# A change to a kernel

A Trainium2 kernel in raw Bass. Each change is traced through the code before it is run; then its result is given, and at the end why.

## The inputs

From the reference program:

~~~python
D_MODEL = 1024
BATCH = 1
SEQ = 256
DEPTH = 2
ATTN_HEADS = 8
ATTN_HEAD_DIM = 64
ATTN_WIDTH = ATTN_HEADS * ATTN_HEAD_DIM
IDX_HEADS = 4
IDX_HEAD_DIM = 64
MAX_TOPK = 256
Q_BLOCK = 128
HGRN_HEADS = 4
HGRN_KEY_DIM = 128
HGRN_VAL_DIM = 128
HGRN_F_WIDTH = HGRN_HEADS * HGRN_KEY_DIM
HGRN_WIDTH = HGRN_HEADS * HGRN_VAL_DIM
HGRN_CHUNK = 64
D_FF = -(-8 * D_MODEL // (3 * 256)) * 256
ROPE_THETA = 10000.0
EPS = 1e-6
IN_WIDTHS = (ATTN_WIDTH, ATTN_WIDTH, ATTN_WIDTH,
             IDX_HEADS * IDX_HEAD_DIM, IDX_HEAD_DIM, IDX_HEADS,
             HGRN_F_WIDTH, HGRN_F_WIDTH, HGRN_WIDTH, HGRN_WIDTH,
             D_MODEL, D_MODEL)
D_IN = sum(IN_WIDTHS)
DEPTH_2 = 1
D_MIX = D_MODEL
ATTN_WIDTH_2 = D_MIX // 2
HEAD_DIM = 64
N_HEADS = ATTN_WIDTH_2 // HEAD_DIM
CONV_WIDTH = D_MIX - ATTN_WIDTH_2
CONV_GROUPS = CONV_WIDTH // HEAD_DIM
CONV_K = 31
D_IN_2 = 3 * ATTN_WIDTH_2 + N_HEADS + 2 * CONV_WIDTH
D_FF_2 = int(math.ceil((8 * D_MODEL / 3) / 256) * 256)
def setup_inputs(seed=0):
    out = dict(first_inputs(seed))
    for name, value in second_inputs(seed + 1).items():
        if name != "x":
            out[name + "_2"] = value
    return out
def setup_inputs(seed=0):
    import zlib
    import numpy as np
    out = dict(_drawn_inputs(seed))
    spreads = {}
    factors = {'norm_mix': 4.07,
     'norm_ffn': 4.4,
     'q_norm': 8.0,
     'k_norm': 8.0,
     'hgrn_norm': 8.0,
     'hgrn_lower_bound': 6.234,
     'conv_b_2': 64.0,
     'conv_ln_g_2': 37.312,
     'conv_ln_b_2': 200.0,
     'mix_pre_g_2': 13.019,
     'mix_post_g_2': 34.224,
     'ffn_pre_g_2': 27.312,
     'ffn_post_g_2': 36.6,
     'ada_b_2': 4.0}
    for name, (base, spread) in spreads.items():
        noise = np.random.default_rng([zlib.crc32(name.encode()), seed]).standard_normal(out[name].shape)
        drawn = base * np.exp(spread * noise) if base else spread * noise
        out[name] = __import__('jax').numpy.asarray(drawn.astype(out[name].dtype))
    for name, factor in factors.items():
        out[name] = (out[name] * factor).astype(out[name].dtype)
    return out
~~~

## The kernel

This version passes the check below. Parts that the changes do not touch are left out, as marked.

~~~python
import math
from contextlib import ExitStack
import numpy as np
import concourse.bass as bass
from concourse import mybir
F32 = mybir.dt.float32
F32R = mybir.dt.float32r
I32 = mybir.dt.int32
U8 = mybir.dt.uint8
ALU = mybir.AluOpType
ACT = mybir.ActivationFunctionType
AX = mybir.AxisListType.X
P = 128
D = 1024
T = 256
NT = T // P
KC = D // P
DH = 64
# ... lines 19 to 21 left out
RH = 4
# ... lines 23 to 25 left out
CONV_K = 31
SCALE = DH ** -0.5
# ... lines 28 to 31 left out
RAW = 6
SPL = 3
UC = 256
COLS = {}
# ... lines 36 to 38 left out
    COLS[_name] = (sum(n for _, n in COLS.values()), _n)
NPAR = sum(n for _, n in COLS.values())
# ... lines 41 to 46 left out
PADW = T + CONV_K - 1
# ... lines 48 to 55 left out
def plan_units():
    units = []
    for b in range(2):
        units += [("tm", b, "iq", W_IQ, UC), ("tm", b, "ikw", W_IK, IKW)]
        for name, w, kind, n in (("aq", W_AQ, "tm", 2), ("ak", W_AK, "tm", 2), ("av", W_AV, "tm", 2),
                                 ("hf", W_HF, "fm", 2), ("hq", W_HQ, "fm", 2), ("hg", W_HG, "fm", 2),
                                 ("ga", W_GA, "fm", 4), ("gb", W_GB, "fm", 4), ("hi", W_HI, "tm", 2)):
            units += [(kind, b, name + str(j), w + UC * j, UC) for j in range(n)]
        units += [("merge", b, j, UC * j, UC) for j in range(4)]
        units += [("out", b, j, UC * j, UC) for j in range(4)]
        units += ffn_units(b)
    for name, w, kind in (("gate0", V_GATE, "fm"), ("val0", V_VAL, "fm"),
                          ("gate1", V_GATE + UC, "fm"), ("val1", V_VAL + UC, "fm"), ("f", V_F, "fm"),
                          ("q0", V_Q, "fm"), ("q1", V_Q + UC, "fm"), ("k0", V_K, "fm"), ("k1", V_K + UC, "fm"),
                          ("v0", V_V, "tm"), ("v1", V_V + UC, "tm")):
        units.append((kind, 2, name, w, UC if name != "f" else P))
    units += [("out", 2, j, UC * j, UC) for j in range(4)]
    units += ffn_units(2)
    return units
UNITS = plan_units()
# ... lines 76 to 82 stand in the diff
    for m in range(len(UNITS)):
        for _ in range(groups.get(m, 0)):
            loads.append(("ada", n_ada))
            n_ada += 1
        loads.append(("unit", m))
    return loads, {x: n for n, x in enumerate(loads)}
def dmas_of(load):
    return 2 if load[0] == "unit" and UNITS[load[1]][0] == "merge" else 1
LOADS, LOAD_OF = plan_raw()
LANDED = []
for _n, _x in enumerate(LOADS):
    LANDED.append((LANDED[_n - RAW] if _n >= RAW else 0) + 16 * dmas_of(_x))
# ... lines 95 to 101 left out
def plan_banks():
    count, bank, last, out = {"act": 0, "dve": 0, "gu": 0}, 0, {}, []
# ... lines 104 to 118 left out
def build(nc, a, out):
    base = (nc.sbuf_base + 31) // 32 * 32
    def at(name, shape, dt, off_kb):
        return nc.alloc_sbuf_tensor_at(name, shape, dt, offset=base + int(off_kb * 1024))[:]
    raw = [at(f"raw{i}", [P, 2048], F32, 8 * i) for i in range(RAW)]
# ... lines 124 to 152 left out
    mdec = [at("decay0", [P, RH, T], F32, 163), at("decay1", [P, RH, T], F32, 120),
# ... lines 154 to 162 left out
    ga = at("gate_a", [P, KC, T], F32, 183)
    gb = at("gate_b", [P, KC, T], F32, 191)
# ... lines 165 to 170 left out
    mskf = at("level_masks_in", [P, len(LEVELS) * P], F32, 191)
    sg = [at(f"silu_g{i}", [P, 512], F32, 183 + 2 * i) for i in range(2)]
    gu = at("gu", [P, 512], F32, 187)
    gu_h = [at(f"gu_hi{i}", [P, 2, T], F32R, 189 + 2 * i) for i in range(2)]
    gu_l = [at(f"gu_lo{i}", [P, 2, T], F32R, 193 + 2 * i) for i in range(2)]
    upad = at("conv_in", [P, 4, PADW], F32, 183)
    cv = at("conv_acc", [P, 4, T], F32, 188)
    sgate = at("conv_gate", [P, 2, T], F32, 192)
    lfa = at("f_abs", [8, T], F32, 152)
    lfm = at("f_min", [8, T], F32, 153)
    cumn = at("cum_f", [P, T], F32, 154)
    y2 = at("y2", [P, KC, T], F32, 159)
    ytmp = at("y2_term", [P, 2, T], F32, 167)
# ... lines 184 to 188 left out
    par = small("params", [P, NPAR])
# ... lines 190 to 192 left out
    ones = small("ones", [P, P])
# ... lines 194 to 204 left out
    cact = small("c_act", [P, KC])
# ... lines 206 to 212 left out
    def pc(name, i=0, n=1):
        o = COLS[name][0] + i
        return par[:, o:o + n]
    S = [nc.alloc_psum_tensor(f"stream{i}", [P, 512], F32)[:] for i in range(4)]
    A = [nc.alloc_psum_tensor(f"steps{i}", [P, 512], F32)[:] for i in range(4)]
    sem = nc.alloc_semaphore
    class Event:
        def __init__(self, name, n=1):
            self.sem, self.n, self.seen = sem(name), n, 0
        def at(self, b, i=0):
            return self.sem, b * self.n + i + 1
        def upto(self, b):
            return self.sem, (b + 1) * self.n
    class Lane:
        def __init__(self, name):
            self.sem, self.count, self.last = sem(name), 0, None
        def step(self):
            self.count += 1
            self.last = (self.sem, self.count)
            return self.sem, 1
        def mark(self, event):
            event.seen += 1
            self.last = (event.sem, event.seen)
# ... lines 236 to 242 stand in the diff
    rope_arg, rope_trig, lb_exp, lb_set, lb_max = (Event(n) for n in ("rope_arg", "rope_trig", "lb_exp", "lb_set", "lb_max"))
    n_sq, n_ms, n_rs, n_hn, n_hi, n_lo = (Event(n, k) for n, k in (
        ("norm_squares", 4), ("norm_sum", 1), ("norm_rstd", 1), ("norm_out", 4), ("norm_hi", 4), ("norm_lo", 4)))
    p_sq, p_ms, p_rs = Event("post_squares", 4), Event("post_sum"), Event("post_rstd")
    x_new = Event("x_updated", 4)
    y_copied = Event("y2_copied", 4)
    x2_new = Event("x2_updated", 4)
    ada_out = Event("ada_evacuated")
    gains_set = Event("gains_set")
    i_rot, i_t, iT_set = Event("index_rotated", 2), Event("index_transposed", 2), Event("index_T_set", 2)
    s_mm, s_relu, s_used, s_sel = (Event(n, k) for n, k in (
        ("score_products", 2), ("score_relu", 2), ("relu_used", 2), ("selected", 2)))
    qk_sq, qk_ss, qk_rs, qk_rot, qk_t, qkT_set = (Event(n, k) for n, k in (
        ("qk_squares", 2), ("qk_sums", 2), ("qk_rstd", 2), ("qk_rotated", 2), ("qk_transposed", 4), ("qkT_set", 4)))
    a_lg, a_mx, a_ex, a_pt, a_pte, a_pv, a_y, a_yt, a_hi, a_lo = (Event(n, k) for n, k in (
        ("logits", 8), ("row_max_set", 2), ("probs_set", 2), ("probs_transposed", 6), ("probsT_set", 6),
        ("attended", 2), ("y_scaled", 2), ("y_transposed", 2), ("ya_hi_set", 2), ("ya_lo_set", 2)))
    r_lf, r_k, r_dif, r_exp, r_m, r_lv, r_o, r_sq, r_var, r_rs, r_y, r_hi, r_lo, r_free = (
        Event(n, k) for n, k in (
            ("log_forget", 1), ("keys_set", 1), ("decay_arg", 8), ("decay_exp", 8), ("decayed", 8),
# ... lines 263 to 274 stand in the diff
        return UNITS[m][2]
    def unit(b, name):
        return next(m for m, u in enumerate(UNITS) if u[1] == b and u[2] == name and u[0] in ("tm", "fm"))
    def ncols(m):
        return {"down": UC, "merge": UC}.get(UNITS[m][0], UNITS[m][4])
    def bank(m, i=0):
        return S[BANKS[m][0][i]]
    def evacuated(m):
        return evac[evac_engine(UNITS[m])], BANKS[m][2]
# ... lines 284 to 291 left out
    def load(sp, n):
        what, i = LOADS[n]
        slot, done = raw[n % RAW], landed[n % RAW]
        if n >= RAW:
            kind, j = LOADS[n - RAW]
            sp.wait_ge(split_lo if kind == "unit" else ada_done, j + 1)
# ... lines 298 to 306 left out
        elif kind == "down":
            src = a["w_ffn_out"][b] if b < 2 else a["w_ffn_out_2"][0]
            sp.dma_start(slot.rearrange("p (k n) -> p k n", n=D),
                         src.rearrange("(k p) n -> p k n", p=P)[:, 2 * name:2 * name + 2, :]).then_inc(done, 16)
        else:
            src = {"tm": "w_in", "fm": "w_in", "out": "w_out", "gate": "w_ffn_in", "up": "w_ffn_in"}[kind]
            if b == 2:
                src = {"w_in": "w_in_2", "w_out": "w_o_2", "w_ffn_in": "w_ffn_in_2"}[src]
# ... lines 315 to 317 left out
    block = ctx.enter_context(nc.Block())
    @block.sync
    def _(sp):
        sp.dma_start(xT, a["x"].rearrange("(c p) t -> p c t", p=P)).then_inc(x_in, 16)
        for n in range(len(LOADS)):
            load(sp, n)
        for j in range(4):
            sp.wait_ge(*x2_new.at(1, j))
            sp.dma_start(out.rearrange("(c p) t -> p c t", p=P)[:, 2 * j:2 * j + 2, :],
                         xT[:, 2 * j:2 * j + 2, :]).then_inc(out_done, 16)
        sp.wait_ge(out_done, 64)
    @block.tensor
    def _(pe):
        cur = [0]
        ada = [0, 0]
# ... lines 333 to 336 left out
        def stream(count, before=None):
            for _ in range(count):
                m = cur[0]
                cur[0] += 1
                kind, b, name, _, _ = UNITS[m]
# ... lines 342 to 355 left out
                if kind == "tm":
                    for t in range(NT):
                        ts = slice(P * t, P * t + P)
                        for k in range(KC):
# ... lines 360 to 363 left out
                            mm = pe.matmul(dst, hh[:, k, ts], lo[:, k, :], start=False, stop=k == KC - 1)
                elif kind == "merge":
                    for half, (x_h, x_l) in enumerate(((ya_h, ya_l), (yh_h, yh_l))):
                        ready(4 * half)
                        for n in range(2):
                            for k in range(4):
                                ws = (slice(None), 4 * half + k, slice(P * n, P * n + P))
                                mm = three(bank(m, half)[:, T * n:T * n + T], hi[ws], lo[ws], x_h[:, k, :],
                                           x_l[:, k, :], k == 0, k == 3)
                elif kind == "down":
# ... lines 374 to 376 left out
                    for n in range(KC):
                        for k in range(2):
                            ws = (slice(None), k, slice(P * n, P * n + P))
                            mm = three(A[n // 2][:, T * (n % 2):T * (n % 2) + T], hi[ws], lo[ws], g_h[:, k, :],
                                       g_l[:, k, :], name == 0 and k == 0 and n % 2 == 0,
                                       name == FS - 1 and k == 1)
                else:
                    for n in range(w // P):
                        for k in range(KC):
# ... lines 386 to 388 left out
                            if kind == "out" and b == 2:
                                x_h, x_l, kk = (ya_h, ya_l, k) if k < 4 else (yh_h, yh_l, k - 4)
                            mm = three(bank(m)[:, T * n:T * n + T], hi[ws], lo[ws], x_h[:, kk, :], x_l[:, kk, :],
# ... lines 392 to 410 stand in the diff
        def norm_sum(ni):
            for k in range(KC):
                if k % 2 == 0:
                    pe.wait_ge(*n_sq.at(ni, k // 2))
                mm = pe.matmul(A[0][:, 0:T], ones, hn[:, k, :], start=k == 0, stop=k == KC - 1)
            mm.then_inc(n_ms.sem, 1)
        def post_sum(i):
            for k in range(KC):
                if k % 2 == 0:
                    pe.wait_ge(*p_sq.at(i, k // 2))
                mm = pe.matmul(A[0][:, 0:T], ones, hn[:, k, :], start=k == 0, stop=k == KC - 1)
            mm.then_inc(p_ms.sem, 1)
        def normed(ni):
            return {2 * j: [n_lo.at(ni, j)] for j in range(4)}
        def transposes(dst_banks, src, ev, chunks):
            for c in range(chunks):
                for t in range(NT):
                    mm = pe.transpose(dst_banks[c // 2][:, T * (c % 2) + P * t:T * (c % 2) + P * t + P],
                                      src[:, t, P * c:P * c + P], ident)
                if c % 2 == 1 or chunks == 1:
                    mm.then_inc(ev.sem, 1)
        def attend(b, qt, free):
            n_s = P * (qt + 1)
            qs = slice(P * qt, P * qt + P)
            for x in free:
                pe.wait_ge(*x)
            for n, h in enumerate(HEAD_ORDER):
                o = DH * (h % 2)
                dst = logit_bank(h)[:, 0:n_s]
                mm = pe.matmul(dst, qT[o:o + DH, h // 2, qs], kT[o:o + DH, h // 2, 0:n_s], start=True, stop=b < 2)
                if b == 2:
                    mm = pe.matmul(dst, ident[o:o + 8, o + h:o + h + 1].broadcast_to([8, P]), cumn[o:o + 8, 0:n_s],
                                   start=False, stop=True)
                if n % 2:
                    mm.then_inc(a_lg.sem, 1)
            yield
            pe.wait_ge(*a_ex.at(b, qt))
            n_t = 0
            for h in range(H):
                for s in range(qt + 1):
                    mm = pe.transpose(A[n_t // 4][:, P * (n_t % 4):P * (n_t % 4) + P], pr[:, h, P * s:P * s + P], ident)
                    n_t += 1
                    if n_t % 4 == 0:
                        mm.then_inc(a_pt.sem, 1)
            yield
            pv = A[2] if qt == 0 else A[0]
            for h in range(H):
                if h % (4 // (qt + 1)) == 0:
                    pe.wait_ge(*a_pte.at(b, (0, 2)[qt] + h // (4 // (qt + 1))))
                for s in range(qt + 1):
                    mm = pe.matmul(pv[:, DH * h:DH * h + DH], prT[:, h, s, :], v[:, s, DH * h:DH * h + DH],
                                   start=s == 0, stop=s == qt)
            mm.then_inc(a_pv.sem, 1)
            yield
            pe.wait_ge(*a_y.at(b, qt))
            dst = A[3] if qt == 0 else A[1]
            for c in range(4):
                mm = pe.transpose(dst[:, P * c:P * c + P], ytm[:, qt, P * c:P * c + P], ident)
            mm.then_inc(a_yt.sem, 1)
            yield
        def feed_forward(b, extra):
            stream(1, extra)
            stream(1)
            pe.wait_ge(*ada_out.at(0, (0, 2, 3)[b]))
            stream(3 * FS - 2)
        def mixer(b):
# ... lines 477 to 483 stand in the diff
                pe.wait_ge(*ada_out.at(0, 1))
            transposes([A[1]], iq, i_t, 2)
            pe.wait_ge(*i_rot.at(b, 1))
            for t in range(NT):
                mm = pe.transpose(A[2][:, P * t:P * t + P], ikr[:, t, :], ident)
            mm.then_inc(i_t.sem, 1)
            stream(1)
            pe.wait_ge(*iT_set.upto(b))
            for qt in range(NT):
# ... lines 493 to 496 left out
                for h in range(IH):
                    rows = slice(DH * (h % 2), DH * (h % 2) + DH)
                    mm = pe.matmul(banks[h % 2][:, T * (h // 2):T * (h // 2) + n_s],
                                   iqT[rows, h // 2, P * qt:P * qt + P], ikT[rows, 0:n_s], start=True, stop=True)
                mm.then_inc(s_mm.sem, 1)
# ... lines 502 to 510 left out
            first = attend(b, 0, [qkT_set.upto(b)])
# ... lines 512 to 515 left out
            pe.wait_ge(*evacuated(unit(b, "av1")))
            next(first)
            stream(1)
            next(first)
            second = attend(b, 1, [a_lo.at(b, 0)])
            next(second)
            stream(1)
            next(second)
            stream(1)
            next(second)
            stream(1)
            next(second)
            pe.wait_ge(*r_k.at(b))
            pe.wait_ge(*evacuated(unit(b, "hq1")))
            pe.wait_ge(*a_lo.at(b, 1))
            for t in range(NT):
                for c in range(RH):
# ... lines 533 to 538 stand in the diff
                if i:
                    pe.wait_ge(*(r_diag.upto(b) if i == 1 else r_free.at(b, 2 * (i - 2) + 1)))
                m = mdec[i % 3]
                for t in range(NT):
                    for c in range(RH):
# ... lines 544 to 550 stand in the diff
                mm = pe.matmul(A[0][:, P * c:P * c + P], mdec[7 % 3][:, c, 0:P], mdec[7 % 3][:, c, P:T],
                               start=True, stop=True)
            mm.then_inc(r_lv.sem, 1)
            pe.wait_ge(*r_free.upto(b))
            pe.wait_ge(*evacuated(unit(b, "hi1")))
            for c in range(RH):
# ... lines 557 to 559 left out
                mm = pe.matmul(dst[:, P:T], v[:, 1, P * c:P * c + P], AT1[:, c, :], start=False, stop=True,
                               skip_group_check=True)
                if c % 2:
                    mm.then_inc(r_o.sem, 1)
            for i in range(2):
                pe.wait_ge(*r_sq.at(b, i))
                pe.matmul(A[i][:, :], ones, scr[:, 2 * i:2 * i + 2, :].rearrange("p c t -> p (c t)"), start=True,
                          stop=True).then_inc(r_var.sem, 1)
            stream(1, {0: [a_lo.upto(b)], 4: [r_lo.at(b)]})
            stream(3)
# ... lines 570 to 585 stand in the diff
        next(first)
        next(first)
        second = attend(2, 1, [a_lo.at(2, 0)])
# ... lines 589 to 597 stand in the diff
        for k in range(4):
            mm = pe.matmul(A[1][:, 0:T], ones, scr[:, k, :], start=k == 0, stop=k == 3)
        mm.then_inc(c_var.sem, 1)
        stream(1, {0: [a_lo.upto(2)], 4: [c_lo.at(0)]})
        stream(3)
# ... lines 603 to 606 left out
    @block.scalar
    def _(act):
        lane = Lane("act_lane")
        cur = [0]
        act.dma_start(par, a["params"]).then_inc(par_in, 16)
        act.dma_start(con, a["consts"]).then_inc(par_in, 16)
        act.dma_start(posi, a["positions"]).then_inc(par_in, 16)
        act.dma_start(mskf, a["masks"]).then_inc(par_in, 16)
        act.dma_start(gqk.rearrange("p l i d -> p (l i d)"), a["gqk"]).then_inc(par_in, 16)
        def f(out_, in_, func, **kw):
            return act.activation(out_, in_, func, **kw)
        def split(m):
            if m >= len(UNITS):
                return
            ld = LOAD_OF[("unit", m)]
            act.wait_ge(landed[ld % RAW], LANDED[ld])
# ... lines 623 to 626 left out
        def tick(n=1):
            for _ in range(n):
                cur[0] += 1
                split(cur[0] - 1 + SPL)
        def here():
            return cur[0] - 1
        def emptied():
            lane.last = (evac["act"], BANKS[here()][2])
            return evac["act"], 1
        def unit_in(m=None):
            act.wait_ge(unit_done, (here() if m is None else m) + 1)
        def b2(m):
            return bank(m).rearrange("p (c t) -> p c t", c=2)
# ... lines 640 to 652 left out
        def post(i, src):
            for j in range(4):
                ins, ready, ev = src(j)
# ... lines 656 to 667 left out
        def attend(b, qt):
            n_s = P * (qt + 1)
            act.wait_ge(*a_mx.at(b, qt))
            for h in range(H):
                ins = f(pr[:, h, 0:n_s], pr[:, h, 0:n_s], ACT.Exp, scale=SCALE, bias=mx[:, qt, h:h + 1],
                        accum_out=den[:, qt, h:h + 1])
                if h == H - 1:
                    ins.then_inc(*lane.mark(a_ex))
                else:
                    ins.then_inc(*lane.step())
            yield
            n_b = 2 * (qt + 1)
            for i in range(n_b):
                act.wait_ge(*a_pt.at(b, (0, 2)[qt] + i))
                if qt == 0:
                    dst = prT[:, 4 * i:4 * i + 4, 0, :]
                else:
                    dst = prT[:, 2 * i:2 * i + 2, :, :].rearrange("p h s q -> p (h s) q")
                f(dst, A[i].rearrange("p (n q) -> p n q", n=4), ACT.Copy).then_inc(*lane.mark(a_pte))
            yield
            act.wait_ge(*a_yt.at(b, qt))
            src = (A[3] if qt == 0 else A[1]).rearrange("p (c q) -> p c q", c=4)
            f(ya_h[:, :, P * qt:P * qt + P], src, ACT.Copy).then_inc(*lane.mark(a_hi))
            yield
# ... lines 692 to 707 left out
        def mixer(b, x_ready):
# ... lines 709 to 729 left out
            for qt in range(NT):
# ... lines 731 to 734 left out
                for i in range(2):
                    src = (A[2 + i] if qt == 0 else A[i]).rearrange("p (c t) -> p c t", c=2)
                    ins = f(rel.rearrange("p (c i) t -> p i c t", i=2)[:, i, :, 0:n_s], src[:, :, 0:n_s], ACT.Relu,
# ... lines 738 to 759 left out
            for i in range(2):
                act.wait_ge(*qk_t.at(b, 2 + i))
                f(kT[:, 2 * i:2 * i + 2, :].rearrange("p c t -> p (c t)"), A[i], ACT.Copy).then_inc(*lane.mark(qkT_set))
            for j in range(2):
# ... lines 764 to 766 left out
                f(scr[:, 2 * j:2 * j + 2, :], b2(here()), ACT.Sigmoid).then_inc(*lane.step())
                f(hk[:, 2 * j:2 * j + 2, :], b2(here()), ACT.Sigmoid, scale=-1.0).then_inc(*emptied())
            first, second = attend(b, 0), attend(b, 1)
# ... lines 770 to 772 left out
            f(hq[:, 0:2, :], b2(here()), ACT.Silu).then_inc(*emptied())
            next(first)
            tick()
            unit_in()
            f(hq[:, 2:4, :], b2(here()), ACT.Silu).then_inc(*emptied())
            tick()
            unit_in()
            f(hg[:, 0:2, :], b2(here()), ACT.Silu).then_inc(*emptied())
            next(first)
            next(second)
            tick()
            unit_in()
            f(hg[:, 2:4, :], b2(here()), ACT.Silu).then_inc(*emptied())
            next(second)
# ... lines 787 to 808 stand in the diff
            for i in range(2):
                rstd(rso[:, 2 * i:2 * i + 2, :].rearrange("p c t -> p (c t)"), A[i], P, r_var.at(b, i), r_rs)
            act.wait_ge(*r_y.at(b))
            f(yh_h, scr, ACT.Copy).then_inc(*lane.mark(r_hi))
            for j in range(4):
                tick()
                act.wait_ge(*g_mix.at(b, j))
                f(hh[:, 2 * j:2 * j + 2, :].rearrange("p c t -> p (c t)"), mixa[j % 2], ACT.Copy).then_inc(*lane.mark(g_hi))
            tick(4)
            norm(2 * b + 1, lambda j: evacuated(UOUT[b] + j))
# ... lines 819 to 823 left out
        act.wait_ge(par_in, 80)
        act.wait_ge(x_in, 16)
        f(cact, pc("c", 0, 8), ACT.Silu).then_inc(*lane.mark(cact_set))
        act.wait_ge(*lb_max.at(0))
        f(lbt[:, 0:2, :], lbt[:, 0:2, :], ACT.Exp).then_inc(*lane.mark(lb_exp))
# ... lines 829 to 844 left out
        f(lfa, lfa, ACT.Exp, scale=-1.0).then_inc(*lane.step())
# ... lines 846 to 865 left out
        for c in range(4):
            ins = f(cv[:, c, :], cv[:, c, :], ACT.Silu, bias=pc("ln_b", c))
# ... lines 868 to 875 left out
    def _(dve):
        lane = Lane("dve_lane")
        cur = [0]
        n_ada = [0, 0]
        tt, ts_, stt = dve.tensor_tensor, dve.tensor_scalar, dve.scalar_tensor_tensor
# ... lines 881 to 891 left out
        def tick(n=1):
            for _ in range(n):
                cur[0] += 1
                split(cur[0] - 1 + SPL)
        def here():
            return cur[0] - 1
        def unit_in(m=None):
            dve.wait_ge(unit_done, (here() if m is None else m) + 1)
        def emptied():
            lane.last = (evac["dve"], BANKS[here()][2])
            return evac["dve"], 1
# ... lines 903 to 915 left out
        def modulation(n):
            dve.wait_ge(ada_done, n_ada[0] + n)
            flat = mod.rearrange("p j c -> p (j c)")[:, 2 * n_ada[0]:2 * (n_ada[0] + n)]
            tt(flat, A[3][:, 0:2 * n], pc("ada_b", 2 * n_ada[0], 2 * n), ALU.add).then_inc(*lane.mark(ada_out))
            n_ada[0] += n
# ... lines 921 to 966 left out
        def attend(b, qt, bias):
            n_s = P * (qt + 1)
            if qt:
                dve.wait_ge(*a_pt.at(b, 1))
            for n, h in enumerate(HEAD_ORDER):
                if n % 2 == 0:
                    dve.wait_ge(*a_lg.at(b, 4 * qt + n // 2))
                dve.tensor_tensor_reduce(pr[:, h, 0:n_s], logit_bank(h)[:, 0:n_s], bias,
                                            1.0, TAKEN, ALU.add, ALU.max, mx[:, qt, h:h + 1]).then_inc(*lane.step())
            dve.wait_ge(*lane.last)
            ts_(mx[:, qt, :], mx[:, qt, :], -SCALE, None, ALU.mult).then_inc(*lane.mark(a_mx))
            yield
            dve.wait_ge(*a_ex.at(b, qt))
            dve.reciprocal(den[:, qt, :], den[:, qt, :]).then_inc(*lane.step())
            dve.wait_ge(*lane.last)
            dve.wait_ge(*a_pv.at(b, qt))
            pv = A[2] if qt == 0 else A[0]
            tt(ytm[:, qt, :].rearrange("p (h d) -> p h d", h=H), pv.rearrange("p (h d) -> p h d", h=H),
                      den[:, qt, :].unsqueeze(2).broadcast_to([P, H, DH]), ALU.mult).then_inc(*lane.mark(a_y))
            yield
            dve.wait_ge(*a_hi.at(b, qt))
            src = (A[3] if qt == 0 else A[1]).rearrange("p (c q) -> p c q", c=4)
            qs = slice(P * qt, P * qt + P)
            tt(ya_l[:, :, qs], src, ya_h[:, :, qs].bitcast(F32), ALU.subtract).then_inc(*lane.mark(a_lo))
            yield
        def decay_arg(b, i):
            m = mdec[i % 3]
            if i < 7:
                h = LEVELS[i]
                mv = m.rearrange("p c (n two h) -> p (c n) two h", two=2, h=h)
                bv = bcum.rearrange("p c (n two h) -> p (c n) two h", two=2, h=h)
                ref = bv[:, :, 0, h - 1:h].broadcast_to([P, RH * T // (2 * h), h])
                if h == CH:
                    dve.tensor_copy(mv[:, :, 1, :], bv[:, :, 1, :]).then_inc(*lane.step())
                else:
                    tt(mv[:, :, 1, :], bv[:, :, 1, :], ref, ALU.subtract).then_inc(*lane.step())
                tt(mv[:, :, 0, :], ref, bv[:, :, 0, :], ALU.subtract).then_inc(*lane.mark(r_dif))
            else:
                mv = m.rearrange("p c (n h) -> p c n h", h=CH)
                bv = bcum.rearrange("p c (n h) -> p c n h", h=CH)
                def last(n):
                    return bv[:, :, n, CH - 1:CH].broadcast_to([P, RH, CH])
                tt(mv[:, :, 0, :], last(0), bv[:, :, 0, :], ALU.subtract).then_inc(*lane.step())
                tt(mv[:, :, 1, :], last(1), bv[:, :, 1, :], ALU.subtract).then_inc(*lane.step())
                dve.tensor_copy(mv[:, :, 2, :], bv[:, :, 2, :]).then_inc(*lane.step())
                tt(mv[:, :, 3, :], bv[:, :, 3, :], last(2), ALU.add).then_inc(*lane.step())
                dve.wait_ge(*lane.last)
                tt(mv[:, :, 0, :], mv[:, :, 0, :], last(1), ALU.add).then_inc(*lane.mark(r_dif))
        def decay_mul(b, i):
            m = mdec[i % 3]
            h = LEVELS[i] if i < 7 else P
            dve.wait_ge(*r_exp.at(b, i))
            mv, qv, kv = (x.rearrange("p c (n two h) -> p (c n) two h", two=2, h=h) for x in (m, hq, hk))
            tt(mv[:, :, 1, :], mv[:, :, 1, :], qv[:, :, 1, :], ALU.mult).then_inc(*lane.step())
            tt(mv[:, :, 0, :], mv[:, :, 0, :], kv[:, :, 0, :], ALU.mult).then_inc(*lane.mark(r_m))
        def take(b, i):
            dve.wait_ge(*(r_free.at(b, 2 * i - 1) if i else r_diag.upto(b)))
            if i == 7:
                dve.wait_ge(*r_lv.at(b, 16))
                dve.tensor_copy(AT0[:, :, P:T], A[0].rearrange("p (c t) -> p c t", c=RH)).then_inc(*lane.mark(r_free))
                return
            for t in range(NT):
                dst = AT0[:, :, 0:P] if t == 0 else AT1
                dve.wait_ge(*r_lv.at(b, 2 + 2 * i + t))
                mask = msk[:, i, :].unsqueeze(1).broadcast_to([P, RH, P])
                dve.copy_predicated(dst, mask, A[2 * ((i + 1) % 2) + t].rearrange("p (c t) -> p c t", c=RH)).then_inc(*lane.mark(r_free))
        def feed_forward(b):
            for i in range(FS):
# ... lines 1035 to 1037 left out
                dve.wait_ge(evac["act"], BANKS[here() - 1][2])
# ... lines 1039 to 1041 left out
                tt(gu, bank(here()), sg[i % 2], ALU.mult).then_inc(*lane.mark(f_gu))
                dve.wait_ge(*f_hi.at(b, i))
                if i >= 2:
                    dve.wait_ge(unit_done, UFF[b] + 3 * (i - 2) + 5)
# ... lines 1046 to 1050 left out
        def mixer(b):
            norm(2 * b, lambda k: pc("norm_mix", 8 * b + k))
            if b == 0:
                setup_tables()
            for i in range(2):
                g = gqk[:, b, i, :].unsqueeze(1).broadcast_to([P, NT, DH])
                tt(tcos[:, i], cosT, g, ALU.mult).then_inc(*lane.step())
# ... lines 1058 to 1064 stand in the diff
            xs, rt = rotate(iq, IH, cosT, sinT)
            tt(xs, xs, rt, ALU.add).then_inc(*lane.mark(i_rot))
            tick()
            dve.wait_ge(*evacuated(unit(b, "ikw")))
            ts_(iwh, ikw[:, :, DH:IKW], IH ** -0.5, None, ALU.mult).then_inc(*lane.step())
            dve.wait_ge(*lane.last)
            xs, rt = rotate(ikw[:, :, 0:DH], 1, cosT, sinT)
            tt(ikr[:, :, 0:DH], ikw[:, :, 0:DH], rot[:, :, 0:DH], ALU.add).then_inc(*lane.step())
            tt(ikr[:, :, DH:P], ikw[:, :, 0:DH], rot[:, :, 0:DH], ALU.add).then_inc(*lane.mark(i_rot))
# ... lines 1074 to 1076 left out
            for _ in select(b, 0):
# ... lines 1078 to 1089 left out
            first, second = attend(b, 0, sel[:, 0, 0:P]), attend(b, 1, sel[:, 1, :])
# ... lines 1091 to 1096 left out
            for c in range(RH):
                ts_(scr[:, c, :], scr[:, c, :], oml[:, b, c:c + 1], 1e-18, ALU.mult, ALU.max).then_inc(*lane.step())
                ins = ts_(hk[:, c, :], hk[:, c, :], oml[:, b, c:c + 1], None, ALU.mult)
                if c == RH - 1:
                    ins.then_inc(*lane.mark(r_k))
                else:
                    ins.then_inc(*lane.step())
# ... lines 1104 to 1114 left out
            for c in range(RH):
                for n in range(T // CH):
                    s = slice(CH * n, CH * n + CH)
                    dve.tensor_tensor_scan(bcum[:, c, s], ones[:, 0:CH], scr[:, c, s], 0.0, ALU.mult, ALU.add).then_inc(*lane.step())
            dve.wait_ge(*lane.last)
            decay_arg(b, 0)
            for t in range(NT):
                dve.wait_ge(*r_lv.at(b, t))
# ... lines 1123 to 1137 stand in the diff
                    stt(scr[:, c, :], A[2 + i][:, T * (c % 2):T * (c % 2) + T], pc("hgrn_norm", b),
                           rso[:, c, :], ALU.mult, ALU.mult).then_inc(*lane.step())
            dve.wait_ge(*lane.last)
# ... lines 1141 to 1146 stand in the diff
                gs = slice(2 * j, 2 * j + 2)
                if j >= 2:
                    dve.wait_ge(*g_lo.at(b, j - 2))
                tt(mixa[j % 2], bank(here(), 0), ga[:, gs, :].rearrange("p c t -> p (c t)"), ALU.mult).then_inc(*lane.step())
                dve.wait_ge(*lane.last)
                tt(mixb, bank(here(), 1), gb[:, gs, :].rearrange("p c t -> p (c t)"), ALU.mult).then_inc(*emptied())
                dve.wait_ge(*lane.last)
                tt(mixa[j % 2], mixa[j % 2], mixb, ALU.add).then_inc(*lane.mark(g_mix))
                dve.wait_ge(*g_hi.at(b, j))
                tt(hl[:, gs, :].rearrange("p c t -> p (c t)"), mixa[j % 2],
                          hh[:, gs, :].rearrange("p c t -> p (c t)").bitcast(F32), ALU.subtract).then_inc(*lane.mark(g_lo))
            for j in range(4):
                tick()
                unit_in()
# ... lines 1161 to 1167 stand in the diff
                x = xT[:, 2 * j:2 * j + 2, :].rearrange("p c t -> p (c t)")
                tt(x, A[j], x, ALU.add).then_inc(*lane.mark(x_new))
        def post(i, g):
            dve.wait_ge(*p_rs.at(i))
            for c in range(KC):
                if c % 2 == 0 and c:
                    dve.wait_ge(*lane.last)
                stt(ytmp[:, c % 2, :], y2[:, c, :], g(c), rs, ALU.mult, ALU.mult).then_inc(*lane.step())
                if c % 2:
                    dve.wait_ge(*lane.last)
                    x = xT[:, c - 1:c + 1, :]
                    tt(x, x, ytmp, ALU.add).then_inc(*lane.mark(x2_new))
        def setup_lb():
            b0, b1 = pc("lb", 0, 4), pc("lb", 4, 4)
# ... lines 1182 to 1187 left out
            tt(lbt[:, 2, :], lbt[:, 0, :], lbt[:, 1, :], ALU.add).then_inc(*lane.step())
# ... lines 1189 to 1200 left out
        def setup_rope():
# ... lines 1202 to 1214 left out
            for i, (dst, turn, add) in enumerate(((sinT[:, :, 32:64], 0.0, 0.0), (cosT[:, :, 0:32], 0.25, math.pi / 2))):
# ... lines 1216 to 1220 left out
                src = ang
                for p_ in parts:
                    dve.wait_ge(*lane.last)
                    stt(r, k, -p_, src, ALU.mult, ALU.add).then_inc(*lane.step())
                    src = r
                dve.wait_ge(*lane.last)
                ts_(r, r, add, math.pi * (1 - 1e-7), ALU.add, ALU.min).then_inc(*lane.step())
                dve.wait_ge(*lane.last)
                ins = ts_(dst, r, -math.pi * (1 - 1e-7), None, ALU.max)
                ins.then_inc(*lane.mark(rope_arg)) if i else ins.then_inc(*lane.step())
        def setup_tables():
            dve.wait_ge(*rope_trig.at(0))
            dve.tensor_copy(cosT[:, :, 32:64], cosT[:, :, 0:32]).then_inc(*lane.step())
            ts_(sinT[:, :, 0:32], sinT[:, :, 32:64], -1.0, None, ALU.mult).then_inc(*lane.step())
            dve.wait_ge(*lane.last)
        dve.memset(ones, 1.0).then_inc(*lane.mark(ones_set))
        for m in range(SPL):
            split(m)
        dve.wait_ge(par_in, 80)
# ... lines 1240 to 1244 left out
        dve.wait_ge(*lane.last)
        ts_(gain[:, 0, :], mod[:, 1, :], 1.0, None, ALU.add).then_inc(*lane.step())
        dve.wait_ge(*lane.last)
# ... lines 1248 to 1254 stand in the diff
            unit_in()
            m = here()
            dve.wait_ge(*evacuated(m - 1))
            ins = tt(upad[:, 2 * j:2 * j + 2, CONV_K - 1:PADW], bank(m).rearrange("p (c t) -> p c t", c=2), sgate,
                     ALU.mult)
            ins.then_inc(*emptied())
        tick()
        unit_in()
        m = here()
        dve.wait_ge(*c_f.at(0))
        ts_(lfm, bank(m)[0:8, 0:T], pc("b_f")[0:8, :], 0.0, ALU.add, ALU.min).then_inc(*emptied())
# ... lines 1266 to 1268 left out
        for t in range(NT):
            s = slice(P * t, P * t + P)
            dve.tensor_tensor_scan(lfa[:, s], ones[0:8, :], lfm[:, s], lfa[:, P * t - 1:P * t] if t else 0.0,
                                      ALU.mult, ALU.add).then_inc(*lane.step())
# ... lines 1273 to 1298 stand in the diff
        ts_(gain[:, 1, :], mod[:, 4, :], 1.0, None, ALU.add).then_inc(*lane.step())
        tt(gain[:, 2, :], mod[:, 2, :], pc("mix_post", 0, 8), ALU.mult).then_inc(*lane.step())
        tt(gain[:, 3, :], mod[:, 5, :], pc("ffn_post", 0, 8), ALU.mult).then_inc(*lane.step())
        dve.wait_ge(*lane.last)
        tt(gain[:, 1, :], gain[:, 1, :], pc("ffn_pre", 0, 8), ALU.mult).then_inc(*lane.step())
        dve.wait_ge(*c_rs.at(0))
        for c in range(4):
            ins = stt(cv[:, c, :], cv[:, c, :], pc("ln_g", c), rs, ALU.mult, ALU.mult)
            ins.then_inc(*lane.mark(c_aff)) if c == 3 else ins.then_inc(*lane.step())
        dve.wait_ge(*c_hi.at(0))
        tt(yh_l, cv, yh_h.bitcast(F32), ALU.subtract).then_inc(*lane.mark(c_lo))
        tick(4)
        post(0, lambda c: gain[:, 2, c:c + 1])
        dve.wait_ge(*lane.last)
# ... lines 1313 to 1318 stand in the diff
        return np.ascontiguousarray(x).reshape(-1, P).T
    conv = np.concatenate([np.ascontiguousarray(i["conv_w_2"][0]).T.reshape(4, P, CONV_K)[c] for c in range(4)], axis=1)
    b_f = np.zeros((P, 1), np.float32)
# ... lines 1322 to 1325 left out
    return np.ascontiguousarray(np.concatenate(parts + [conv, b_f], axis=1))
# ... lines 1327 to 1364 left out
~~~

## The check

Each version is built for the chip and then run in the instruction-level simulator with its race detector on. The run must end, and the outputs must be finite and agree with the reference within bounds. A version can fail by a data race, a semaphore race, a deadlock, NaN or inf, wrong values, a read of memory that it has not written, or a refusal by the build. The simulator fills memory that was never written with NaN and refuses most reads of bytes that still belong to an earlier tile.

## Change 1, to the kernel above

~~~diff
--- before.py
+++ after.py
@@ -76,7 +76,7 @@
 U0 = {b: min(n for n, u in enumerate(UNITS) if u[1] == b) for b in range(3)}
 UOUT = {b: min(n for n, u in enumerate(UNITS) if u[:2] == ("out", b)) for b in range(3)}
 UFF = {b: min(n for n, u in enumerate(UNITS) if u[:2] == ("gate", b)) for b in range(3)}
-ADA_GROUPS = [(UFF[0], 4), (U0[1], 4), (UFF[1], 4), (UOUT[2], 12)]
+ADA_GROUPS = [(UFF[0], 6), (U0[1], 6), (UFF[1], 6), (U0[2], 6)]
 def plan_raw():
     loads, n_ada = [], 0
     groups = {at + SPL: n for at, n in ADA_GROUPS}
@@ -236,7 +236,7 @@
             return event.sem, 1
     landed = [sem(f"raw_landed{i}") for i in range(RAW)]
     split_hi, split_lo, unit_done = sem("split_hi"), sem("split_lo"), sem("unit_done")
-    ada_done = sem("ada_done")
+    ada_summed, ada_done = sem("ada_summed"), sem("ada_done")
     evac = {"act": sem("evac_by_act"), "dve": sem("evac_by_dve")}
     x_in, par_in, out_done = sem("x_in"), sem("params_in"), sem("out_done")
     ones_set, cact_set = Event("ones_set"), Event("cact_set")
@@ -263,12 +263,14 @@
             ("pair_products", 17), ("recurrence_out", 2), ("o_squares", 2), ("o_sum", 2), ("o_rstd", 2),
             ("yh_set", 1), ("yh_hi_set", 1), ("yh_lo_set", 1), ("pairs_taken", 15)))
     r_diag = Event("diagonals_taken", 2)
+    g_sig = Event("gates_set", 2)
     g_mix, g_hi, g_lo = Event("mixed", 4), Event("mixed_hi", 4), Event("mixed_lo", 4)
     f_gu, f_hi, f_lo = Event("gu_set", FS), Event("gu_hi_set", FS), Event("gu_lo_set", FS)
     evac["gu"] = f_gu.sem
+    pad_set = Event("conv_padding_set")
     c_f, c_cum, c_conv, c_ms, c_mu, c_cen, c_sq, c_var, c_rs, c_aff, c_act, c_hi, c_lo = (
         Event(n, k) for n, k in (
-            ("f_parts", 1), ("cum_set", 1), ("conv_set", 1), ("conv_sum", 1), ("conv_mean", 1),
+            ("f_parts", 1), ("cum_set", 1), ("conv_set", 4), ("conv_sum", 1), ("conv_mean", 1),
             ("conv_centred", 1), ("conv_squares", 1), ("conv_var", 1), ("conv_rstd", 1), ("conv_affine", 1),
             ("conv_silu", 1), ("conv_hi_set", 1), ("conv_lo_set", 1)))
     def name_of(m):
@@ -392,19 +394,15 @@
                                        k == 0, k == KC - 1)
                 mm.then_inc(unit_done, 1)
         def modulation(n):
-            if ada[1] == 0:
-                pe.wait_ge(*cact_set.at(0))
-            else:
+            if ada[1]:
                 pe.wait_ge(*ada_out.at(0, ada[1] - 1))
             for j in range(n):
                 i = ada[0]
-                ld = LOAD_OF[("ada", i)]
-                pe.wait_ge(landed[ld % RAW], LANDED[ld])
-                w = raw[ld % RAW].rearrange("p (k n) -> p k n", n=UC)
+                pe.wait_ge(ada_summed, i + 1)
+                w = raw[LOAD_OF[("ada", i)] % RAW]
                 for c in range(2):
-                    for k in range(KC):
-                        mm = pe.matmul(A[3][:, 2 * j + c:2 * j + c + 1], w[:, k, P * c:P * c + P],
-                                       cact[:, k:k + 1], start=k == 0, stop=k == KC - 1)
+                    mm = pe.matmul(A[3][:, 2 * j + c:2 * j + c + 1], w[:, P * c:P * c + P], ones[:, 0:1],
+                                   start=True, stop=True)
                 mm.then_inc(ada_done, 1)
                 ada[0] += 1
             ada[1] += 1
@@ -477,7 +475,7 @@
             ni = 2 * b
             norm_sum(ni)
             if b == 1:
-                modulation(4)
+                modulation(6)
             stream(3, normed(ni))
             pe.wait_ge(*i_rot.at(b, 0))
             if b == 1:
@@ -533,6 +531,7 @@
                     mm = pe.matmul(A[t][:, P * c:P * c + P], hk[:, c, P * t:P * t + P], hq[:, c, P * t:P * t + P],
                                    start=True, stop=True)
                 mm.then_inc(r_lv.sem, 1)
+            stream(1)
             for i in range(7):
                 stream(1)
                 pe.wait_ge(*r_m.at(b, i))
@@ -544,7 +543,6 @@
                         x = m[:, c, P * t:P * t + P]
                         mm = pe.matmul(A[2 * ((i + 1) % 2) + t][:, P * c:P * c + P], x, x, start=True, stop=True)
                     mm.then_inc(r_lv.sem, 1)
-            stream(1)
             pe.wait_ge(*r_m.at(b, 7))
             pe.wait_ge(*r_free.at(b, 11))
             for c in range(RH):
@@ -570,16 +568,17 @@
             stream(1, {2 * j: [g_lo.at(b, j)] for j in range(4)})
             stream(3)
             norm_sum(ni + 1)
-            modulation(4)
+            modulation(6)
             feed_forward(b, normed(ni + 1))
         pe.wait_ge(*ones_set.at(0))
         mixer(0)
         mixer(1)
         norm_sum(4)
+        modulation(6)
         stream(5, normed(4))
         stream(6)
         pe.wait_ge(*c_cum.at(0))
-        first = attend(2, 0, [evacuated(unit(2, "k1"))])
+        first = attend(2, 0, [evacuated(unit(2, "k1")), ada_out.at(0, 3)])
         next(first)
         next(first)
         pe.wait_ge(*evacuated(unit(2, "v1")))
@@ -589,9 +588,8 @@
         for _ in range(4):
             next(second)
         pe.wait_ge(*a_lo.at(2, 1))
-        modulation(12)
         for k in range(4):
-            pe.wait_ge(*c_conv.at(0))
+            pe.wait_ge(*c_conv.at(0, k))
             mm = pe.matmul(A[0][:, 0:T], ones, cv[:, k, :], start=k == 0, stop=k == 3)
         mm.then_inc(c_ms.sem, 1)
         pe.wait_ge(*c_sq.at(0))
@@ -787,22 +785,28 @@
             for j in range(2):
                 tick()
                 unit_in()
-                f(ga[:, 2 * j:2 * j + 2, :], b2(here()), ACT.Sigmoid).then_inc(*emptied())
+                f(ga[:, 2 * j:2 * j + 2, :], b2(here()), ACT.Copy).then_inc(*emptied())
             next(second)
             act.wait_ge(*r_k.at(b))
             for c in range(RH):
                 ins = f(scr[:, c, :], scr[:, c, :], ACT.Ln, bias=lbs[:, b, c:c + 1])
                 ins.then_inc(*lane.mark(r_lf)) if c == RH - 1 else ins.then_inc(*lane.step())
             order = [("ga", 2), ("ga", 3), ("gb", 0), ("gb", 1), ("gb", 2), ("gb", 3), ("hi", 0), ("hi", 1)]
+            act.wait_ge(*r_dif.at(b, 0))
+            f(mdec[0], mdec[0], ACT.Exp).then_inc(*lane.mark(r_exp))
             for i, (w, j) in enumerate(order):
                 tick()
-                act.wait_ge(*r_dif.at(b, i))
-                f(mdec[i % 3], mdec[i % 3], ACT.Exp).then_inc(*lane.mark(r_exp))
                 unit_in()
                 if w == "hi":
                     f(v[:, :, UC * j:UC * j + UC], b2(here()), ACT.Copy).then_inc(*emptied())
                 else:
-                    f((ga if w == "ga" else gb)[:, 2 * j:2 * j + 2, :], b2(here()), ACT.Sigmoid).then_inc(*emptied())
+                    f((ga if w == "ga" else gb)[:, 2 * j:2 * j + 2, :], b2(here()), ACT.Copy).then_inc(*emptied())
+                if i < 7:
+                    act.wait_ge(*r_dif.at(b, i + 1))
+                    f(mdec[(i + 1) % 3], mdec[(i + 1) % 3], ACT.Exp).then_inc(*lane.mark(r_exp))
+            act.wait_ge(*evacuated(unit(b, "gb3")))
+            for gate in (ga, gb):
+                f(gate, gate, ACT.Sigmoid).then_inc(*lane.mark(g_sig))
             for i in range(2):
                 act.wait_ge(*r_o.at(b, i))
                 f(scr[:, 2 * i:2 * i + 2, :].rearrange("p c t -> p (c t)"), A[2 + i], ACT.Square).then_inc(*lane.mark(r_sq))
@@ -1058,7 +1062,7 @@
                 tt(tsin[:, i, :, 0:32], sinT[:, :, 0:32], g[:, :, 32:64], ALU.mult).then_inc(*lane.step())
                 tt(tsin[:, i, :, 32:64], sinT[:, :, 32:64], g[:, :, 0:32], ALU.mult).then_inc(*lane.step())
             if b == 1:
-                modulation(4)
+                modulation(6)
             tick()
             dve.wait_ge(*evacuated(unit(b, "iq")))
             dve.wait_ge(*lane.last)
@@ -1123,15 +1127,15 @@
                 dst = AT0[:, :, 0:P] if t == 0 else AT1
                 tt(dst, A[t].rearrange("p (c t) -> p c t", c=RH),
                           ident.unsqueeze(1).broadcast_to([P, RH, P]), ALU.mult).then_inc(*lane.mark(r_diag))
-            for i in range(1, 10):
-                if 1 <= i <= 8:
-                    tick()
-                if i < 8:
-                    decay_arg(b, i)
-                if i - 1 < 8:
-                    decay_mul(b, i - 1)
+            for i in range(8):
+                tick()
+                decay_mul(b, i)
                 if i >= 2:
                     take(b, i - 2)
+                if i < 7:
+                    decay_arg(b, i + 1)
+            take(b, 6)
+            take(b, 7)
             for i in range(2):
                 dve.wait_ge(*r_rs.at(b, i))
                 for c in range(2 * i, 2 * i + 2):
@@ -1141,6 +1145,7 @@
             tt(scr, scr, hg, ALU.mult).then_inc(*lane.mark(r_y))
             dve.wait_ge(*r_hi.at(b))
             tt(yh_l, scr, yh_h.bitcast(F32), ALU.subtract).then_inc(*lane.mark(r_lo))
+            dve.wait_ge(*g_sig.upto(b))
             for j in range(4):
                 tick()
                 unit_in()
@@ -1161,7 +1166,7 @@
                 x = xT[:, 2 * j:2 * j + 2, :].rearrange("p c t -> p (c t)")
                 tt(x, bank(here()), x, ALU.add).then_inc(*emptied())
             norm(2 * b + 1, lambda k: pc("norm_ffn", 8 * b + k))
-            modulation(4)
+            modulation(6)
             feed_forward(b)
             unit_in()
             for j in range(4):
@@ -1248,7 +1253,8 @@
         tt(gain[:, 0, :], gain[:, 0, :], pc("mix_pre", 0, 8), ALU.mult).then_inc(*lane.step())
         dve.wait_ge(*lane.last)
         norm(4, lambda k: gain[:, 0, k:k + 1], lambda k: mod[:, 0, k:k + 1])
-        dve.memset(upad[:, :, 0:CONV_K - 1], 0.0).then_inc(*lane.step())
+        modulation(6)
+        dve.memset(upad[:, :, 0:CONV_K - 1], 0.0).then_inc(*lane.mark(pad_set))
         ts_(vis, vis, -NEG, None, ALU.add).then_inc(*lane.step())
         for j in range(2):
             tick(2)
@@ -1273,26 +1279,11 @@
             dve.wait_ge(*lane.last)
         ts_(cumn[0:8, :], lfa, -1.0 / SCALE, None, ALU.mult).then_inc(*lane.step())
         ts_(cumn[64:72, :], lfa, -1.0 / SCALE, None, ALU.mult).then_inc(*lane.mark(c_cum))
-        def conv(taps):
-            for j in taps:
-                for c in range(4):
-                    w = par[:, COLS["conv_w"][0] + CONV_K * c + j:COLS["conv_w"][0] + CONV_K * c + j + 1]
-                    src = upad[:, c, j:j + T]
-                    if j == 0:
-                        ts_(cv[:, c, :], src, w, pc("conv_b", c), ALU.mult, ALU.add).then_inc(*lane.step())
-                    else:
-                        dve.wait_ge(lane.sem, lane.count - 3)
-                        ins = stt(cv[:, c, :], src, w, cv[:, c, :], ALU.mult, ALU.add)
-                        ins.then_inc(*lane.mark(c_conv)) if j == CONV_K - 1 and c == 3 else ins.then_inc(*lane.step())
-        for n in range(6):
-            conv(range(3 * n, 3 * n + 3))
-            tick()
+        tick(6)
         for qt in range(NT):
             dve.wait_ge(*lane.last)
             for _ in attend(2, qt, vis[:, T - P * (qt + 1):T]):
                 pass
-        conv(range(18, CONV_K))
-        modulation(12)
         dve.wait_ge(*c_mu.at(0))
         dve.wait_ge(*lane.last)
         tt(cv, cv, rs.unsqueeze(1).broadcast_to([P, 4, T]), ALU.subtract).then_inc(*lane.mark(c_cen))
@@ -1313,6 +1304,39 @@
         norm(5, lambda k: gain[:, 1, k:k + 1], lambda k: mod[:, 3, k:k + 1])
         feed_forward(2)
         post(1, lambda c: gain[:, 3, c:c + 1])
+    @block.gpsimd
+    def _(pool):
+        lane = Lane("pool_lane")
+        pool.wait_ge(par_in, 80)
+        pool.wait_ge(*cact_set.at(0))
+        for i in range(sum(n for _, n in ADA_GROUPS)):
+            ld = LOAD_OF[("ada", i)]
+            pool.wait_ge(landed[ld % RAW], LANDED[ld])
+            w = raw[ld % RAW].rearrange("p (k n) -> p k n", n=UC)
+            pool.tensor_scalar(w[:, 0, :], w[:, 0, :], cact[:, 0:1], None, ALU.mult).then_inc(*lane.step())
+            for k in range(1, KC):
+                pool.wait_ge(*lane.last)
+                ins = pool.scalar_tensor_tensor(w[:, 0, :], w[:, k, :], cact[:, k:k + 1], w[:, 0, :], ALU.mult, ALU.add)
+                if k < KC - 1:
+                    ins.then_inc(*lane.step())
+                else:
+                    ins.then_inc(ada_summed, 1)
+        pool.wait_ge(*pad_set.at(0))
+        pool.wait_ge(*evacuated(unit(2, "val1")))
+        first = lane.count
+        for j in range(CONV_K):
+            for c in range(4):
+                o = COLS["conv_w"][0] + CONV_K * c + j
+                w, src = par[:, o:o + 1], upad[:, c, j:j + T]
+                if j == 0:
+                    pool.tensor_scalar(cv[:, c, :], src, w, pc("conv_b", c), ALU.mult, ALU.add).then_inc(*lane.step())
+                else:
+                    pool.wait_ge(lane.sem, first + 4 * (j - 1) + c + 1)
+                    ins = pool.scalar_tensor_tensor(cv[:, c, :], src, w, cv[:, c, :], ALU.mult, ALU.add)
+                    if j == CONV_K - 1:
+                        ins.then_inc(c_conv.sem, 1)
+                    else:
+                        ins.then_inc(*lane.step())
     ctx.close()
 def _params(i):
     def cols(x):
~~~

### Trace

1. Diff, in order.
- `ADA_GROUPS` becomes 6,6,6,6, with the last group moved to `U0[2]`.
- New semaphores are `ada_summed`, `g_sig` (2 per b), `pad_set` and GpSimd's `pool_lane`. `c_conv` now counts 4.
- PE `modulation` reads a sum made in raw row 0, times `ones`.
- PE calls `modulation(6)` four times. Its `stream(1)` moves before the level loop.
- PE mixes in `ada_out.at(0, 3)` for `attend(2,0)` and `c_conv.at(0, k)`.
- ACT copies gates and applies Sigmoid to `ga`, `gb` later. Its Exp order shifts.
- DVE reorders `decay_mul`, `take` and `decay_arg`, and waits on `g_sig`. Its conv is removed.
- GpSimd gains the modulation sums and the conv.

2. Raw ring, 6 slots. The sum of groups is 24, times 2 columns = 48 = 6*8 columns of `mod`, as before. Can six ada loads fill the ring and block a split? Group 3 is inserted before unit U0[2]+3. Its loads take the slots of units U0[2]-3 to U0[2]+2. Unit U0[2]+2 is split at `split(cur[0] - 1 + SPL)` when the tick is at U0[2]-1, the last unit of the previous layer. All six slots therefore free without any b=2 tick. Unit U0[2]+3 then waits for `ada_done`, which PE raises in `modulation(6)` before `stream(5)`, and DVE and ACT need that unit only at their first b=2 tick, after norm(4). The same arithmetic holds at UFF[0], U0[1] and UFF[1]. No cycle there.

3. Raw data hazard. GpSimd waits `landed[ld % RAW]`, rewrites `w[:, 0, :]`, and each step waits `lane.last`. It increments `ada_summed` on the k=7 instruction. PE waits `ada_summed, i + 1`, reads `w[:, P*c:P*c+P]` (the first 256 columns of the slot, equal to k=0) and then raises `ada_done`, on which the next load waits. Columns k=1..7 are read only by GpSimd, and each later step is chained, so the DMA overwrite is ordered. `cact` is covered by `cact_set`. `ones` is covered by `pe.wait_ge(*ones_set.at(0))`. The value is sum over p of sum over k of w*c, the same product.

4. A[3] and `mod`. Each group writes 12 columns, each with start and stop. At group 3, A[3] last held the down output, read by DVE at `x_new`. `norm_sum(4)` follows squares of the updated x. `attend(2,0)` has the added `ada_out.at(0, 3)`. Feed-forward indices (0,2,3) name groups UFF[0], UFF[1] and U0[2]. `gain[:, 0]` needs `mod[:, 1]`, columns 8 to 15, from groups 0 and 1 (24 columns). `mod[:, 4]` and `mod[:, 5]` come from group 3; DVE reads them after attention, whose `a_lg` wait follows PE's `ada_out` wait. `feed_forward(2)` no longer gets fresh protection of A[3] from a late modulation, but PE has waited `a_lo.at(2, 1)`, after every DVE and ACT attention read.

5. PE level loop. Eight streams remain: one before and seven inside (ga2, then ga3, gb0..gb3, hi0, hi1). If a split of unit here+3 needs unit `here` streamed (lines left out), is there a cycle? DVE tick i then needs order[i] streamed. PE streams order[i] in trip i-1 before its `r_m` wait, after level i-2, whose `r_m` DVE gave in trip i-2. For i=0 it is streamed before the loop. The moved stream supplies precisely that unit.

6. ACT against DVE. ACT does Exp(0) after `r_dif.at(b,0)`, which DVE issues before its loop.
- Trip 0: ACT ticks, copies ga2 and waits r_dif 1. DVE ticks, does mul(0) with r_exp 0, and arg(1) marks r_dif 1.
- Trip 3: DVE mul(3) uses the Exp(3) made by ACT in trip 2, then take(1) and arg(4).
- Trip 6: take(4), arg(7). ACT Exp(7) in its trip 6.
- Trip 7: mul(7), take(5), then take(6) and take(7). PE level 7 waits r_m 7 and `r_free.at(b, 11)`, which is take(5).
No engine waits on something behind its own position.

7. Reuse of `mdec` and banks. arg(3) rewrites mdec[0] after take(0), which waited level 0 products. arg(i+1) reuses the buffer of i-2, whose take is the preceding call. arg(7) rewrites mdec[1] after take(4). Level 2 writes A[2], A[3] after r_free of take(0). Level 7 writes A[0] after take(5), which read A[0] and A[1]. take(7) waits r_lv index 16, the seventeenth increment: 2+14+1.

8. Gates. Copies into `ga` and `gb` increment the evac counter. ACT waits for gb3's count, which covers earlier copies on the same counter, then applies Sigmoid in place. DVE waits `g_sig.upto(b)` = 2(b+1) before merge. ACT reaches Sigmoid without needing anything from DVE's merge. Is `v` overwritten early by hi0? ACT reaches that copy having already waited r_dif 6, the same guard as before.

9. Conv on GpSimd. `upad` takes 4*286*4 = 4576 bytes from 183 KiB, ending below `cv` at 188. `cv` ends at 192, where `sgate` starts. Padding is covered by `pad_set`, the val halves by `evacuated(unit(2, "val1"))`, and par by 80. `lane.count` is 24*7 = 168 = `first`. For j=1, c=0 the wait is 169, the j=0, c=0 step. For j=30, c=3 it is 168+116+4 = 288, the last j=29 step. No later lane count is needed, as j=30 uses `c_conv`. Reused `cv` bytes (among others gu, gu_h, ga, gb) had readers finished before norm(4), hence before `pad_set`.

10. Conv consumers. PE waits `c_conv` 1 to 4 and reads `cv[:, k, :]`. DVE's centring waits `c_mu`, after `c_ms`, so all four channels are done. Later `sg` writes over `upad` follow the same chain. DVE's removed conv carried lane waits; was `vis` relying on them? The scans step and wait on the same lane counter after `vis`, so `vis` is complete. The removed loop's six ticks are kept as `tick(6)`.

11. Operands: every GpSimd operand is fp32 SBUF with [P,1] scalars, no PSUM. GpSimd supports elementwise two-input work; the Trainium skill does not name `scalar_tensor_tensor` there, which leaves a small build risk. Same-partition chains are waited anyway.

12. No fault follows from the printed lines. The riskiest new access is the in-place sum in the raw slot, closed by `pe.wait_ge(ada_summed, i + 1)` and the load's `ada_done` wait. Next is the reordered decay loop, closed by `take(b, i - 2)` before `decay_arg(b, i + 1)`. The forecast is a pass.

Verdict before the run: it passes the check (chance of passing: 86 in 100).

### Result

The version was refused by the build.

~~~text
ValueError: I-13345: Engine Pool is invalid for TensorScalarPtr instruction. Must be DVE. A scalar_tensor_tensor runs only on the Vector engine (DVE), and the compiler refuses the program. Use nc.vector.scalar_tensor_tensor
  line 1386, in kernel: build(nc, aps, out)
  line 1307, in build: @block.gpsimd
  line 1319, in _: ins = pool.scalar_tensor_tensor(w[:, 0, :], w[:, k, :], cact[:, k:k + 1], w[:, 0, :], ALU.mult, ALU.add)
~~~

## Trying a fix

The build refuses `scalar_tensor_tensor` on Pool at line 1319, the accumulation of taps `k = 1..7` in the new `@block.gpsimd`; step 11 noted this only as a risk. The preceding `tensor_scalar` was not the line refused. The conv repeats the slip: 30 taps times 4 channels. Each fused call must become a pointer-scalar product and a `tensor_tensor` add, both still on Pool, with a wait between. In the modulation each `w[:, k, :]` is used once, so its product can overwrite it. The conv needs a separate term because `upad` windows overlap. Taking channels one after another supplies it without guessing at free memory: `cv[:, 3, :]` serves channels 0 to 2, and the finished channel 0 of `upad` serves channel 3.

~~~diff
--- before.py
+++ after.py
@@ -1317,5 +1317,7 @@
             for k in range(1, KC):
                 pool.wait_ge(*lane.last)
-                ins = pool.scalar_tensor_tensor(w[:, 0, :], w[:, k, :], cact[:, k:k + 1], w[:, 0, :], ALU.mult, ALU.add)
+                pool.tensor_scalar(w[:, k, :], w[:, k, :], cact[:, k:k + 1], None, ALU.mult).then_inc(*lane.step())
+                pool.wait_ge(*lane.last)
+                ins = pool.tensor_tensor(w[:, 0, :], w[:, 0, :], w[:, k, :], ALU.add)
                 if k < KC - 1:
                     ins.then_inc(*lane.step())
@@ -1324,7 +1326,8 @@
         pool.wait_ge(*pad_set.at(0))
         pool.wait_ge(*evacuated(unit(2, "val1")))
-        first = lane.count
-        for j in range(CONV_K):
-            for c in range(4):
+        for c in range(4):
+            term = cv[:, 3, :] if c < 3 else upad[:, 0, 0:T]
+            for j in range(CONV_K):
+                pool.wait_ge(*lane.last)
                 o = COLS["conv_w"][0] + CONV_K * c + j
                 w, src = par[:, o:o + 1], upad[:, c, j:j + T]
@@ -1332,8 +1335,9 @@
                     pool.tensor_scalar(cv[:, c, :], src, w, pc("conv_b", c), ALU.mult, ALU.add).then_inc(*lane.step())
                 else:
-                    pool.wait_ge(lane.sem, first + 4 * (j - 1) + c + 1)
-                    ins = pool.scalar_tensor_tensor(cv[:, c, :], src, w, cv[:, c, :], ALU.mult, ALU.add)
+                    pool.tensor_scalar(term, src, w, None, ALU.mult).then_inc(*lane.step())
+                    pool.wait_ge(*lane.last)
+                    ins = pool.tensor_tensor(cv[:, c, :], cv[:, c, :], term, ALU.add)
                     if j == CONV_K - 1:
-                        ins.then_inc(c_conv.sem, 1)
+                        ins.then_inc(*lane.mark(c_conv))
                     else:
                         ins.then_inc(*lane.step())
~~~

No fused call remains on Pool. Waits on `lane.last` separate each product from its add and each add from the next overwrite; `lane.mark(c_conv)` carries that across channels, and `c_conv` still rises once per channel in order 0 to 3. No memory is added. Remaining risks are a later refusal of pointer-scalar `tensor_scalar` on Pool, and a second fault in the reordered decay loop or raw ring, which the build refusal kept from running. Chance of passing: 77 in 100.

The patched version passed the check.

The run confirms that the build takes pointer-scalar `tensor_scalar` and `tensor_tensor` on Pool, and that the whole program passes; it was not run on a chip. The patch cures the fault for the check and keeps both jobs on Pool. It gives up the four interleaved conv channels. "must become" is too strong: a multiply by a broadcast `cact` through `tensor_tensor` was another possible form. None of the three hunks was tested alone.

## Why change 1 failed

The instruction itself decides the case, not its operands: the message leaves the fused step to the Vector engine alone, and that rule comes from the message. Before the change the conv's fused step was `stt`, bound to `dve.scalar_tensor_tensor`, and the modulation products ran as matmuls on PE, so Pool was never asked for one.

On a chip. The build refuses this version, so no program exists and nothing reaches a chip.

The trace in hindsight. Step 11 went wrong. It says "every GpSimd operand is fp32 SBUF with [P,1] scalars, no PSUM" and then passes the instruction on "GpSimd supports elementwise two-input work". Operand memory and dtype were checked, but whether Pool accepts this instruction was assumed. The step called the doubt "a small build risk", and step 12 left it out of the risks that it ranked.

The printed code gave a warning, not a proof: the fused calls printed outside the new block go through `tt, ts_, stt = dve.tensor_tensor, dve.tensor_scalar, dve.scalar_tensor_tensor`, and the printed lines show none issued from `pool` before the change.

The counts of the failing version recheck: 24 * 7 = 168 lane steps, a last conv wait of 288, 17 `r_lv` increments, and 4576 bytes for `upad`. Step 4 has a slip that does no harm: `mod[:, 4]` is columns 32 to 39, and group 3 writes columns 36 to 47, so `mod[:, 4]` comes from groups 2 and 3 together. DVE writes both groups before it reads them. The patched version keeps the reordered decay loop and the order of the raw ring's loads and waits as they were, and it passed, so the refusal hid no second fault there that the check finds. The patch does rewrite the sums inside a raw slot, which now also write `w[:, k, :]`, and the order of the conv, so the pass does not test the failing version's own form of those two parts.

To carry over. When a change moves work to another engine, check each instruction by name against what that engine accepts, as well as its operands. A fused `scalar_tensor_tensor` on Pool is refused by the build, while the patched version uses `tensor_scalar` and `tensor_tensor` there.
